# A change to a kernel

A Trainium2 kernel in raw Bass. Each change is traced through the code before it is run; then its result is given, and at the end why.

## The inputs

From the reference program:

~~~python
D_MODEL = 2048
BATCH = 1
SEQ = 512
DEPTH = 1
DEC_BATCH = 8
DEC_SEQ = 8
PAST_LEN = 512
PAGE_SIZE = 128
N_HEADS = 8
HEAD_DIM = 128
D_ATT = N_HEADS * HEAD_DIM
N_KV_HEADS = 2
GROUP = N_HEADS // N_KV_HEADS
IDX_HEADS = 16
IDX_DIM = 64
TOPK_MAX = 256
D_CONV = 1024
CONV_WIDTH = 31
N_META = 16
Q_BLOCK = 128
N_BRANCH = 2
DEEPNORM_ALPHA = (2.0 * DEPTH) ** 0.25
DEEPNORM_BETA = (8.0 * DEPTH) ** -0.25
LN_EPS = 1e-5
NEG = -1e30
IN_SPLITS = (D_ATT, N_KV_HEADS * HEAD_DIM, N_KV_HEADS * HEAD_DIM, IDX_HEADS * IDX_DIM, IDX_DIM,
             IDX_HEADS, D_ATT, 2 * D_CONV, D_CONV, N_BRANCH * D_MODEL)
D_IN = sum(IN_SPLITS)
kernel_name = 'dsa_conformer_gated_hybrid_step'
_drawn_inputs = setup_inputs
def setup_inputs(seed: int = 0) -> dict:
    key = jax.random.key(seed)
    ks = jax.random.split(key, 24)
    n_pages = PAST_LEN // PAGE_SIZE
    n_used = DEC_BATCH * n_pages
    n_phys = (n_used * 5 + 3) // 4
    f32 = jnp.float32
    nrm = lambda k, s: jax.random.normal(k, s, f32)
    page_table = jax.random.permutation(ks[6], n_phys)[:n_used].reshape(DEC_BATCH, n_pages).astype(jnp.int32)
    return {
        'x_prompt': nrm(ks[0], (BATCH, SEQ, D_MODEL)),
        'x_sample': nrm(ks[1], (DEC_BATCH, DEC_SEQ, D_MODEL)),
        'cache_k': nrm(ks[2], (n_phys, PAGE_SIZE, N_KV_HEADS, HEAD_DIM)),
        'cache_v': nrm(ks[3], (n_phys, PAGE_SIZE, N_KV_HEADS, HEAD_DIM)),
        'cache_idx_k': nrm(ks[4], (n_phys, PAGE_SIZE, IDX_DIM)),
        'state_conv': 0.5 * nrm(ks[5], (DEC_BATCH, CONV_WIDTH - 1, D_CONV)),
        'page_table': page_table,
        'meta_tokens': nrm(ks[7], (N_META, D_MODEL)),
        'w_in': nrm(ks[8], (D_MODEL, D_IN)) * D_MODEL ** -0.5,
        'ln_idx_g': 1.0 + 0.05 * nrm(ks[9], (IDX_DIM,)),
        'ln_idx_b': 0.02 * nrm(ks[10], (IDX_DIM,)),
        'w_dw': nrm(ks[11], (CONV_WIDTH, D_CONV)) * CONV_WIDTH ** -0.5,
        'b_dw': 0.02 * nrm(ks[12], (D_CONV,)),
        'ln_conv_g': 1.0 + 0.05 * nrm(ks[13], (D_CONV,)),
        'ln_conv_b': 0.02 * nrm(ks[14], (D_CONV,)),
        'w_att_out': nrm(ks[15], (D_ATT, D_MODEL)) * (D_ATT ** -0.5 * DEEPNORM_BETA),
        'w_conv_out': nrm(ks[16], (D_CONV, D_MODEL)) * (D_CONV ** -0.5 * DEEPNORM_BETA),
        'w_o': nrm(ks[17], (D_MODEL, D_MODEL)) * (D_MODEL ** -0.5 * DEEPNORM_BETA),
        'ln_post_g': 1.0 + 0.05 * nrm(ks[18], (D_MODEL,)),
        'ln_post_b': 0.02 * nrm(ks[19], (D_MODEL,)),
    }
def setup_inputs(seed=0):
    import zlib
    import numpy as np
    out = dict(_drawn_inputs(seed))
    spreads = {}
    factors = {'b_dw': 8.0, 'ln_conv_g': 8.0, 'ln_conv_b': 47.727, 'ln_post_b': 2.917, 'cache_k': 2.939}
    for name, (base, spread) in spreads.items():
        noise = np.random.default_rng([zlib.crc32(name.encode()), seed]).standard_normal(out[name].shape)
        drawn = base * np.exp(spread * noise) if base else spread * noise
        out[name] = __import__('jax').numpy.asarray(drawn.astype(out[name].dtype))
    for name, factor in factors.items():
        out[name] = (out[name] * factor).astype(out[name].dtype)
    return out
~~~

## The kernel

This version passes the check below. Parts that the changes do not touch are left out, as marked.

~~~python
from contextlib import ExitStack
import concourse.bass as bass
import numpy as np
# ... lines 4 to 9 stand in the diff
AX_X = mybir.AxisListType.X
ds = bass.ds
P = 128
D = 2048
SEQ = 512
META = 16
LP = SEQ + META
DB = 8
DS = 8
PAST = 512
PAGES = PAST // P
HEADS, DH, KVH = 8, 128, 2
GROUP = HEADS // KVH
IH, IDIM = 16, 64
DC = 1024
CW = 31
TAIL = CW - 1
ALPHA = 2.0 ** 0.25
EPS = 1e-5
TOK = LP + DB * DS
HALF = TOK // 2
OUTT = slice(META, TOK)
OUTW = TOK - META
OUTH = OUTW // 2
YROWS = [P, P, P, P, OUTW - 4 * P]
IQ0 = P
IQW = TOK - IQ0
KC = D // P
# ... lines 38 to 50 left out
TOP_S = min(256, LS // 4)
# ... lines 52 to 57 stand in the diff
ZA_FIRST = N_CU - N_ZA
N_END = 117
C_OF = N_IQ
# ... lines 61 to 84 left out
        at = 4 * P + r if r < LAST else PAST + r % DS
# ... lines 86 to 102 left out
LANDED = landed_after()
def build(nc, x_prompt, x_sample, cache_k, cache_v, cache_idx_k, state_conv, page_table,
# ... lines 105 to 112 left out
    def at(name, shape, dt, offset):
        return nc.alloc_sbuf_tensor_at(name, shape, dt, offset=base + offset)
# ... lines 115 to 120 stand in the diff
    w_extra = at("w_extra", [P, 2, D], F32R, (TILES + 2) * D * 4)
    W0 = 2 * XB
    BL = KC * P * 4
# ... lines 124 to 129 stand in the diff
    qT = at("qT", [P, 8, TOK], F32, B0)
    iqT = at("iqT", [P, 8, TOK], F32, B0 + HB)
    zc = at("zc", [P, 8, TOK], F32, B0 + HB)
    vpage = at("vpage", [P, 4, PAGES, 2 * DH], F32, B0 + HB)
# ... lines 134 to 141 stand in the diff
    w_last = at("w_last", [P, 2, SHALF], F32, R0 + 5760)
    kv = at("kv", [P, TILES, 2 * KVH * DH], F32, R0 + 7104)
    v_new = at("v_new", [DS, DB // 2, KVH * DH], F32, R0 + 7104)
# ... lines 145 to 152 left out
    tmp_gate = at("tmp_gate", [P, 2, OUTW], F32, S0 + 7264)
# ... lines 154 to 167 left out
    U = at("U", [P, 8, UW], F32, R0)
    tmp_lin = at("tmp_lin", [P, 2, TOK], F32, R0 + 27584)
    tmp_tanh = at("tmp_tanh", [P, 2, TOK], F32, R0 + 27584 + 4736)
# ... lines 171 to 177 left out
    M0 = B0 + 2 * XB
# ... lines 179 to 190 left out
    c_sum = at("c_sum", [P, TOK], F32, M0 + 3488 + 2368)
    c_rstd = at("c_rstd", [P, TOK], F32, M0 + 3488 + 4736)
    tailT = at("tailT", [P, 8, TAIL + DB * DS], F32, M0 + 3488 + 4736)
# ... lines 194 to 199 stand in the diff
    wcol = small[:, 48:56]
# ... lines 201 to 206 left out
    ymv = small[:, 112:114]
# ... lines 208 to 213 stand in the diff
        def sem(name):
            return ctx.enter_context(nc.semaphore(name))
        x_here = [sem(f"x_here{i}") for i in range(10)]
# ... lines 217 to 222 stand in the diff
        dw_here = sem("dw_here")
        pages_here = sem("pages_here")
        raw_here = [sem("raw_here0"), sem("raw_here1")]
        hi_ready = sem("hi_ready")
        lo_ready = sem("lo_ready")
        block_used = sem("block_used")
        xhi_ready = sem("xhi_ready")
        slice_used = sem("slice_used")
        xlo_ready = sem("xlo_ready")
        kvT_out = sem("kvT_out")
        kvT_ready = sem("kvT_ready")
# ... lines 234 to 241 left out
        tile_taken = sem("tile_taken")
# ... lines 243 to 300 left out
        conv_summed = sem("conv_summed")
# ... lines 302 to 339 left out
        def w_cols(c0, k0=0, kn=KC, width=P, w=w_in):
# ... lines 341 to 349 left out
        HEAD_UNITS = 3 * IH
# ... lines 351 to 356 left out
        unit_bank = [(4, 5, 6, 7, 1, 3)[u % 6] for u in range(HEAD_UNITS)]
# ... lines 358 to 367 left out
        Y_BANK = 4
# ... lines 369 to 375 left out
            return [(h0 + j, before + j, j // per, (j % per) * 2 * P) for j in range(nh)]
# ... lines 377 to 382 stand in the diff
            def buffer_free(n):
                sp.wait_ge(hi_ready, n - 1)
                sp.wait_ge(lo_ready, n - 1)
            def load_rows(n, w, k0, c0):
                if n >= 2:
                    buffer_free(n)
                sp.dma_start(raw[:, n % 2, :].rearrange("p (k c) -> p k c", k=4),
                             w[k0 * P:(k0 + 4) * P, c0:c0 + 512].rearrange("(k p) c -> p k c", p=P)
                             ).then_inc(raw_here[n % 2], 16)
# ... lines 392 to 532 left out
            def branch_pair(i):
                for b in range(2):
                    n = N_BR + 2 * i + b
                    buffer_free(n)
                    for c, w in ((0, w_att_out), (1, w_conv_out)):
                        sp.dma_start(raw[:, n % 2, c * DC:(c + 1) * DC].rearrange("p (k c) -> p k c", k=8),
                                     w[:, (2 * i + b) * P:(2 * i + b + 1) * P].rearrange("(k p) c -> p k c", p=P)
                                     ).then_inc(raw_here[n % 2], 16)
# ... lines 541 to 548 stand in the diff
                for g, dst in ((0, gate0), (1, gate1)):
# ... lines 550 to 555 left out
            sp.wait_ge(block_used, N_WO)
# ... lines 557 to 579 left out
        def _(pool):
            steps = [0]
            def link(ins):
                steps[0] += 1
                ins.then_inc(pool_step, 1)
                pool.wait_ge(pool_step, steps[0])
            def split_lo(n, buf, width=KC * P):
                pool.wait_ge(hi_ready, n + 1)
                nc.gpsimd.tensor_tensor(wlo[:, buf, 0:width], raw[:, buf, 0:width],
                                        whi[:, buf, 0:width].bitcast(F32), ALU.subtract).then_inc(lo_ready, 1)
            for k in range(8):
# ... lines 591 to 594 left out
                else:
                    pool.wait_ge(hi_ready, n + 1)
                nc.gpsimd.tensor_tensor(wlo[:, n, c], raw[:, n, c], whi[:, n, c].bitcast(F32), ALU.subtract
# ... lines 598 to 614 stand in the diff
                t, lin, q = tmp_tanh[:, s, OUTT], tmp_lin[:, s, OUTT], qT[:, j, OUTT]
                link(nc.gpsimd.tensor_tensor(t, t, lin, ALU.mult))
                link(nc.gpsimd.tensor_tensor(t, t, lin, ALU.add))
                pool.wait_ge(s_o_taken, 2)
                nc.gpsimd.tensor_tensor(q, q, t, ALU.mult).then_inc(za_used, 1)
            def silu_zc(n, j):
                pool.wait_ge(tile_taken, n - C_OF + 3)
# ... lines 622 to 624 left out
                nc.gpsimd.tensor_tensor(lin, t, lin, ALU.add).then_inc(zc_done, 1)
            def sum_conv(k):
                pool.wait_ge(conv_done, k + 1)
                sums = c_sum[:, LP:TOK].rearrange("p (b t) -> p b t", b=DB)
                before, before_s = c_sum[:, META:LP], sums
                if k == 1:
                    before, before_s = U[:, 0, TAIL + META:EXT], sample_cols(U, 0)[:, :, TAIL:]
# ... lines 632 to 652 stand in the diff
                                    ALU.subtract).then_inc(lo_ready, 1)
            src, dst = (N_END - 1) % 2, N_END % 2
# ... lines 655 to 660 left out
        def _(act):
            def split_hi(n, buf, landed, width=KC * P, first=False):
                act.wait_ge(raw_here[buf], landed)
                if not first:
                    act.wait_ge(block_used, n - 1)
                nc.scalar.activation(whi[:, buf, 0:width], raw[:, buf, 0:width], ACT.Copy).then_inc(hi_ready, 1)
            def tile_ps(b, width=OUTH):
                return ps[:, 2 * b:2 * b + 2, 0:width]
            def pairs(a):
                return a.rearrange("p (h t) -> p h t", h=2)
# ... lines 671 to 683 stand in the diff
                if k < 8:
                    n, q = divmod(k, 4)
                    c = slice(512 * q, 512 * q + 512)
                    act.wait_ge(first_here[3 * n + q] if q < 3 else raw_here[n], 16)
                    nc.scalar.activation(whi[:, n, c], raw[:, n, c], ACT.Copy
# ... lines 689 to 711 stand in the diff
                    act.wait_ge(idx_out, u + 1)
                    if u >= 8:
                        act.wait_ge(relu_used, u - 7)
# ... lines 715 to 721 stand in the diff
            nc.scalar.activation(ikiw[0:ROWS[4], 4, :], ps[0:ROWS[4], 5, 320:400], ACT.Copy).then_inc(ikiw_ready, 1)
            next_hi(N_IQ)
# ... lines 724 to 733 left out
            nc.scalar.activation(ikT2[:, 0:512], ps[:, 7, :], ACT.Copy).then_inc(turned_taken, 1)
            act.wait_ge(turned, 2)
            nc.scalar.activation(ikT2[:, 512:LP], ps[:, 4, 0:LAST], ACT.Copy)
            nc.scalar.activation(ik_new[:, :], ps[:, 4, LAST:80], ACT.Copy).then_inc(turned_taken, 1)
            take_iq(2)
            for g in range(5):
                take_units(UNITS_BY[g], UNITS_BY[g] + 2)
                next_hi(N_IQ + 3 + g)
                take_units(UNITS_BY[g] + 2, UNITS_BY[g + 1])
                take_iq(3 + g)
            take_units(UNITS_BY[5], HEAD_UNITS)
            for q in range(8):
                n = N_Q + q
                next_hi(n)
                if q == 0:
                    act.wait_ge(relu_used, HEAD_UNITS)
                    act.wait_ge(idx_stored, 16 * 6)
                if q == 1:
# ... lines 752 to 761 left out
                if q == PROD_PAIRS + 1:
                    act.wait_ge(sums_out, PRODS)
                    s4 = bias[0:SROWS, bias_at[4] + PAD:]
                    nc.scalar.activation(s4[:, 0:512], ps[0:SROWS, 6, :], ACT.Copy).then_inc(last_scored, 1)
# ... lines 766 to 777 stand in the diff
                if 1 <= s <= GROUPS:
# ... lines 779 to 815 left out
            def exps(s):
# ... lines 817 to 823 left out
                if s == S_LAST:
                    act.wait_ge(last_max, 1)
                    nc.scalar.activation(probs_last[:, :], probs_last[:, :], ACT.Exp, bias=neg_max[:, 0:1],
                                         accum_out=exp_sum[:, 0:1]).then_inc(last_exp, 1)
                if s in (S_NEW[1], S_NEW[3]):
                    half = S_NEW.index(s) // 2
                    for g in range(KVH):
                        act.wait_ge(s_max, 2 * half + g + 1)
                        nc.scalar.activation(scores_s[:, g, 0:LS], scores_s[:, g, 0:LS], ACT.Exp,
                                             bias=neg_max[:, g:g + 1], accum_out=exp_sum[:, g:g + 1]).then_inc(s_exp, 1)
            for s in range(PAIRS):
# ... lines 835 to 841 stand in the diff
                            store_biases()
                        if s == GROUPS - 1:
                            load_biases_last()
                        if s == S_LAST:
# ... lines 846 to 897 stand in the diff
                                         ps[0:TAIL + DB * DS, 6:8, :], ACT.Copy).then_inc(tail_ready, 1)
            def normed(j):
# ... lines 900 to 903 left out
                nc.scalar.activation(tmp_lin[:, b, META:LP], U[:, j, TAIL + META:EXT], ACT.Identity,
                                     scale=half_g[:, j:j + 1], bias=half_b[:, j:j + 1])
                nc.scalar.activation(tmp_lin[:, b, LP:TOK].rearrange("p (b t) -> p b t", b=DB),
                                     sample_cols(U, j)[:, :, TAIL:], ACT.Identity,
                                     scale=half_g[:, j:j + 1], bias=half_b[:, j:j + 1]).then_inc(lin_ready, 1)
                act.wait_ge(lin_ready, j + 1)
# ... lines 910 to 929 stand in the diff
                    nc.scalar.activation(c_rstd[:, OUTT], c_sum[:, OUTT], ACT.Sqrt).then_inc(std_ready, 1)
# ... lines 931 to 939 stand in the diff
                    act.wait_ge(c_ready, k - 7)
                nc.scalar.activation(xhi[:, k, OUTT], qT[:, k, OUTT] if k < 8 else zc[:, k - 8, OUTT], ACT.Copy
                                     ).then_inc(xhi_ready, 1)
# ... lines 943 to 972 left out
        def _(dve):
            steps = [0]
            def link(ins):
                steps[0] += 1
                ins.then_inc(dve_step, 1)
                dve.wait_ge(dve_step, steps[0])
            link(nc.vector.memset(ones[:, :], 1.0 / DC))
            dve.sem_inc(ones_ready, 1)
            link(nc.vector.memset(mv, 1.0))
            for k in range(KC):
# ... lines 983 to 988 stand in the diff
                r = ROWS[t]
                link(nc.vector.bn_stats(st[0:r, 6 * t:6 * t + 6], ikiw[0:r, t, 0:IDIM]))
                link(nc.vector.bn_aggr(mv[0:r, 2 * t:2 * t + 2], st[0:r, 6 * t:6 * t + 6]))
            var = mv.rearrange("p (t c) -> p t c", c=2)[:, :, 1]
            nc.vector.tensor_scalar(var, var, EPS, None, ALU.add).then_inc(ik_var, 1)
# ... lines 994 to 1232 left out
            for j in range(8):
                row, new = U[:, j, :], sample_cols(U, j)[:, :, TAIL:]
# ... lines 1235 to 1248 left out
            for j in range(8):
                row, new = U[:, j, :], sample_cols(U, j)[:, :, TAIL:]
# ... lines 1251 to 1254 left out
                if j >= 1:
# ... lines 1256 to 1262 stand in the diff
            def low_mixed(j):
                dve.wait_ge(mhi_ready, j + 1)
                nc.vector.tensor_tensor(mlo[:, j, :], m_tmp[:, j % 2, 0:SEQ], mhi[:, j, 0:SEQ].bitcast(F32),
                                        ALU.subtract).then_inc(mlo_ready, 1)
                nc.vector.tensor_tensor(mboth[:, j, DB * DS:], m_tmp[:, j % 2, SEQ:], mhi[:, j, SEQ:].bitcast(F32),
                                        ALU.subtract).then_inc(mlo_ready, 1)
# ... lines 1269 to 1317 left out
        def _(pe):
# ... lines 1319 to 1348 left out
            def tile_block(buf, bank, k0=0, kn=KC, t0=META, width=OUTH, each=None):
                w = [t[:, buf, :].rearrange("p (k c) -> p k c", k=KC) for t in (whi, wlo)]
                for k in range(k0, k0 + kn):
                    for half in range((TOK - t0) // width):
                        for m, (b, x) in enumerate(((0, xhi), (0, xlo), (1, xhi))):
                            ins = mm(ps[:, bank + half, 0:width], w[b][:, k, :],
                                     x[:, k, t0 + half * width:t0 + (half + 1) * width],
                                     start=(k == k0 and m == 0), stop=(k == k0 + kn - 1 and m == 2))
# ... lines 1357 to 1369 stand in the diff
            def tiles(n0, count, **cols):
                turns = count // 4
# ... lines 1372 to 1380 left out
            for n in range(4):
                w = [t[:, n % 2, :].rearrange("p (k c) -> p k c", k=4) for t in (whi, wlo)]
                for k in range(4):
# ... lines 1384 to 1397 left out
                    pe.wait_ge(xlo_ready, 4 * n + k + 1)
                    for c in range(2 * KVH):
                        for m, (b, x) in enumerate(((0, xhi), (0, xlo), (1, xhi))):
                            for half in range(2):
# ... lines 1402 to 1419 stand in the diff
                for c in range(2 * KVH):
# ... lines 1421 to 1426 left out
            for t in range(TILES):
# ... lines 1428 to 1434 stand in the diff
            pe.wait_ge(kv_ready, TILES)
# ... lines 1436 to 1443 left out
            def idx_units(u0, u1):
                for u in range(u0, u1):
                    h, i = head_units[u]
                    n = (i + 1) * P
                    half = slice(64 * (h % 2), 64 * (h % 2) + 64)
# ... lines 1449 to 1454 stand in the diff
            pe.wait_ge(turned_taken, 2)
# ... lines 1456 to 1638 left out
            tiles(N_G2 + 4, 2)
            one_tile(N_BR - 2, 0)
# ... lines 1641 to 1647 stand in the diff
                                 x[:, k, META + half * OUTH:META + (half + 1) * OUTH],
                                 start=(k % 8 == 0 and m == 0), stop=(k % 8 == 7 and m == 2))
            ins.then_inc(block_used, 1)
            def branch(n, buf, o):
                block_ready(n)
                tile_block(buf, o, 0, 8)
                tile_block(buf, o + 2, 8, 8).then_inc(block_used, 1)
            pe.wait_ge(tile_taken, N_BR - C_OF + 2)
# ... lines 1656 to 1666 left out
            for t in Y_ORDER:
                rows_block(N_END - 3, (N_END - 3) % 2, mhi, mlo, 4, False, False, y_out, ready=(t == 0), some=(t,),
                           bank=Y_BANK)
# ... lines 1670 to 1706 left out
~~~

## The check

Each version is built for the chip and then run in the instruction-level simulator with its race detector on. The run must end, and the outputs must be finite and agree with the reference within bounds. A version can fail by a data race, a semaphore race, a deadlock, NaN or inf, wrong values, a read of memory that it has not written, or a refusal by the build. The simulator fills memory that was never written with NaN and refuses most reads of bytes that still belong to an earlier tile.

## Change 1, to the kernel above

~~~diff
--- before.py
+++ after.py
@@ -4,6 +4,8 @@
 from concourse import mybir
 F32 = mybir.dt.float32
 F32R = mybir.dt.float32r
+F16 = mybir.dt.float16
+BF16 = mybir.dt.bfloat16
 I32 = mybir.dt.int32
 ALU = mybir.AluOpType
 ACT = mybir.ActivationFunctionType
@@ -52,6 +54,11 @@
 EXT = TAIL + LP
 UW = EXT + DB * (TAIL + DS)
 N_KV, N_IK, N_IQ, N_Q, N_GT, N_ZA, N_CU, N_Z2, N_G2, N_BR, N_WO = 0, 4, 5, 13, 21, 45, 47, 71, 77, 85, 101
+EXP_MASK = 127 << 23
+EXP_ONE = 2.0 ** 23
+MARGIN = 2
+SCALE_UP = 2.0 ** (77 - MARGIN)
+SCALE_DOWN = 2.0 ** (50 + MARGIN)
 CHUNKS = 8
 CU_STEP = 3
 N_TAIL = N_G2 - 2
@@ -115,6 +122,7 @@
     XB = KC * TOK * 4
     xhi = at("xhi", [P, KC, TOK], F32R, 0)
     xlo = at("xlo", [P, KC, TOK], F32R, XB)
+    x16 = at("x16", [P, KC, 2, TOK], F16, 0)
     y = at("y", [P, TILES, D], F32, 0)
     post_g = at("post_g", [P, D], F32, TILES * D * 4)
     post_b = at("post_b", [P, D], F32, (TILES + 1) * D * 4)
@@ -124,6 +132,10 @@
     raw = at("raw", [P, 2, KC * P], F32, W0)
     whi = at("whi", [P, 2, KC * P], F32R, W0 + 2 * BL)
     wlo = at("wlo", [P, 2, KC * P], F32R, W0 + 4 * BL)
+    whi16 = at("whi16", [P, 2, KC * P], F16, W0 + 2 * BL)
+    wlo16 = at("wlo16", [P, 2, KC * P], F16, W0 + 4 * BL)
+    squares = at("squares", [P, KC * P], BF16, W0 + 3 * BL)
+    scaled = at("scaled", [P, KC * P], F32, W0 + 5 * BL)
     B0 = W0 + 6 * BL
     HB = 8 * TOK * 4
     xn = at("xn", [P, KC, TOK], F32, B0)
@@ -134,8 +146,11 @@
     dist_c = at("dist_c", [P, 2 * LP], F32, B0 + HB)
     idx_kT = at("idx_kT", [P, DB // 2, PAST], F32, B0 + HB + 4224)
     relus = at("relus", [P, 8, 4 * P], F32, B0)
-    idx_gb = at("idx_gb", [P, 2, IDIM], F32, B0 + 17408)
     R0 = B0 + 2 * HB
+    idx_gb = at("idx_gb", [P, 2, IDIM], F32, R0 + 6272)
+    ikw = at("ikw", [P, 2, KC * 80], F32R, R0 + 7104)
+    x_squares = at("x_squares", [P, KC, TOK], BF16, R0 + 17344)
+    first_squares = at("first_squares", [P, KC * P], BF16, R0 + 17344)
     kT = at("kT", [P, KVH, TOK], F32, R0)
     ik_new = at("ik_new", [P, DB * DS], F32, R0 + 4736)
     iq_last = at("iq_last", [P, IH // 2 * LAST], F32, R0 + 5248)
@@ -194,6 +209,10 @@
     yst = at("yst", [P, TILES, 24], F32, M0 + 3488 + 4736)
     m_tmp = at("m_tmp", [P, 2, OUTW], F32, M0 + 3488)
     ident = cst[:, C_ID:C_ID + P]
+    ones16 = at("ones16", [P, P], BF16, M0 + 11680)
+    few32 = at("few32", [P, 18], F32, M0 + 11936)
+    few16 = at("few16", [P, 4], BF16, M0 + 12032)
+    fewint = at("fewint", [P, 4], I32, M0 + 12064)
     st = small[:, 0:30]
     mv = small[:, 30:40]
     rs = small[:, 40:45]
@@ -208,6 +227,12 @@
     y_rstd = small[:, 114:119]
     wait_carrier = small[:, 124:125]
     wcol_last = small[:, 125:127]
+    w_sq, w_sq16 = few32[:, 0:2], few16[:, 0:2]
+    w_norm, w_scale, w_back = few32[:, 2:4], few32[:, 4:6], few32[:, 6:8]
+    x_sq, x_sq16 = few32[:, 8:9], few16[:, 2:3]
+    x_norm, x_scale, x_back = few32[:, 9:10], few32[:, 10:11], few32[:, 11:12]
+    w_half = fewint[:, 0:1]
+    x_half, x_inverse = fewint[:, 2:3], fewint[:, 3:4]
     with ExitStack() as ctx:
         ps_t = ctx.enter_context(nc.psum_tensor("ps", [P, 8 * 512], F32))
         ps = ps_t[:, :].rearrange("p (b n) -> p b n", b=8)
@@ -217,6 +242,11 @@
         ones_ready = sem("ones_ready")
         first_here = [sem(f"first_here{i}") for i in range(6)]
         first_hi = sem("first_hi")
+        squares_step = sem("squares_step")
+        x_norm_here = sem("x_norm_here")
+        norm_here = sem("norm_here")
+        scale_step = sem("scale_step")
+        x_scale_ready = sem("x_scale_ready")
         first_lo = sem("first_lo")
         consts_here = sem("consts_here")
         consts2_here = sem("consts2_here")
@@ -377,6 +407,15 @@
         def sample_cols(a, j):
             v = a[:, j, EXT:UW] if isinstance(j, int) else a[:, ds(j, 1), EXT:UW].rearrange("p a w -> p (a w)")
             return v.rearrange("p (b w) -> p b w", b=DB)
+        def norm_slot(n):
+            return (n - N_IQ) % 2
+        def norm_col(n):
+            return ps[:, 2 * norm_slot(n), 511:512]
+        def squares_at(n):
+            return 2 * (n - N_IQ) + 4
+        HALF_AT, SCALE_AT, SCALED_AT, INVERSE_AT, BACK_AT = 1, 2, 3, 4, 5
+        def scale_at(n, step):
+            return 5 * (n - N_IQ) + step
         block = ctx.enter_context(nc.Block())
         @block.sync
         def _(sp):
@@ -541,8 +580,8 @@
             branch_pair(0)
             for s in gate_stored:
                 sp.wait_ge(s, 16 * 16)
-            sp.wait_ge(xhi_ready, 2 * KC)
-            sp.wait_ge(xlo_ready, 2 * KC)
+            sp.wait_ge(xhi_ready, 3 * KC)
+            sp.wait_ge(xlo_ready, 3 * KC)
             for i in range(8):
                 if i:
                     branch_pair(i)
@@ -598,17 +637,44 @@
                                         ).then_inc(first_lo if q < 3 else lo_ready, 1)
             for n in range(2, N_IK):
                 split_lo(n, n % 2)
-            split_lo(N_IK, 0, KC * 80)
-            with pool.Fori(0, (N_Q + 2 - N_IQ) // 2) as i:
-                for b in range(2):
-                    split_lo(N_IQ + b + i * 2, (N_IQ + b) % 2)
+            pool.wait_ge(hi_ready, N_IK + 1)
+            nc.gpsimd.tensor_tensor(ikw[:, 1, :], raw[:, 0, 0:KC * 80], ikw[:, 0, :].bitcast(F32), ALU.subtract
+                                    ).then_inc(lo_ready, 1)
+            def split_scaled(n, times):
+                slot, buf = norm_slot(n), n % 2
+                scale, back = w_scale[:, slot:slot + 1], w_back[:, slot:slot + 1]
+                pool.wait_ge(norm_here, n - N_IQ + 1)
+                nc.gpsimd.tensor_scalar(w_half, w_norm[:, slot:slot + 1].bitcast(I32), 2.0 ** -24, None, ALU.mult
+                                        ).then_inc(scale_step, 1)
+                pool.wait_ge(scale_step, scale_at(n, HALF_AT))
+                nc.gpsimd.tensor_scalar(scale.bitcast(I32), w_half, -EXP_ONE, (204 - MARGIN) * EXP_ONE, ALU.mult, ALU.add
+                                        ).then_inc(scale_step, 1)
+                pool.wait_ge(scale_step, scale_at(n, SCALE_AT))
+                pool.wait_ge(lo_ready, n)
+                if n == N_IQ:
+                    pool.wait_ge(block_used, N_IK)
+                nc.gpsimd.tensor_scalar(scaled[:, :], raw[:, buf, :], scale, None, ALU.mult).then_inc(scale_step, 1)
+                pool.wait_ge(scale_step, scale_at(n, SCALED_AT))
+                pool.wait_ge(hi_ready, n + 1)
+                nc.gpsimd.tensor_tensor(wlo16[:, buf, :], scaled[:, :], whi16[:, buf, :], ALU.subtract
+                                        ).then_inc(lo_ready, 1)
+                pool.wait_ge(tile_taken, n - C_OF + 1)
+                nc.gpsimd.tensor_scalar(back.bitcast(I32), w_half, EXP_ONE, (50 + MARGIN) * EXP_ONE, ALU.mult, ALU.add
+                                        ).then_inc(scale_step, 1)
+                pool.wait_ge(scale_step, scale_at(n, INVERSE_AT))
+                nc.gpsimd.tensor_scalar(back, back, times, x_back, ALU.mult, ALU.mult).then_inc(scale_step, 1)
+            pool.wait_ge(x_scale_ready, 1)
+            for n in range(N_IQ, N_Q):
+                split_scaled(n, 1.0)
+            for n in range(N_Q, N_Q + 3):
+                split_scaled(n, DH ** -0.5)
             pool.wait_ge(relu_used, HEAD_UNITS)
             pool.wait_ge(hi_ready, N_Q + 3)
             nc.gpsimd.memset(qT[:, :, 0:META], 0.0).then_inc(q_cleared, 1)
-            with pool.Fori(0, (N_ZA - N_Q - 2) // 2) as i:
-                for b in range(2):
-                    split_lo(N_Q + 2 + b + i * 2, (N_Q + b) % 2)
-            split_lo(N_ZA, N_ZA % 2)
+            for n in range(N_Q + 3, N_GT):
+                split_scaled(n, DH ** -0.5)
+            for n in range(N_GT, N_ZA + 1):
+                split_scaled(n, 0.5)
             def silu_za(n, j):
                 pool.wait_ge(tile_taken, n - C_OF + 3)
                 s = j % 2
@@ -632,21 +698,24 @@
                 nc.gpsimd.tensor_tensor(c_sum[:, META:LP], before, U[:, k, TAIL + META:EXT], ALU.add)
                 link(nc.gpsimd.tensor_tensor(sums, before_s, sample_cols(U, k)[:, :, TAIL:], ALU.add))
             sum_after = {N_CU + CU_STEP * k + (9 if k < CHUNKS - 1 else 8): k for k in range(1, CHUNKS)}
-            for n in range(N_ZA, N_G2):
-                split_lo(n + 1, (n + 1) % 2)
-                if n in sum_after:
-                    sum_conv(sum_after[n])
-                if n == N_CU + CU_STEP * (CHUNKS - 1) + 8:
-                    pool.sem_inc(conv_summed, 1)
+            def silu(n):
                 path, j = kind_at(n)
                 if path == "za":
                     silu_za(n, j)
                 if path == "zc":
                     silu_zc(n, j)
-            with pool.Fori(0, (N_BR - N_G2) // 2) as i:
-                for b in range(2):
-                    split_lo(N_G2 + 1 + b + i * 2, (N_G2 + 1 + b) % 2)
-            for n in range(N_BR + 1, N_END - 2):
+            for n in range(N_ZA, N_G2):
+                split_scaled(n + 1, 0.5)
+                if n in sum_after:
+                    sum_conv(sum_after[n])
+                if n == N_CU + CU_STEP * (CHUNKS - 1) + 8:
+                    pool.sem_inc(conv_summed, 1)
+                if n > N_ZA:
+                    silu(n - 1)
+            silu(N_G2 - 1)
+            for n in range(N_G2 + 1, N_BR):
+                split_scaled(n, 0.5)
+            for n in range(N_BR, N_END - 2):
                 split_lo(n, n % 2)
             pool.wait_ge(hi_ready, N_END - 1)
             nc.gpsimd.tensor_tensor(w_extra[:, 1, :], raw[:, (N_END - 2) % 2, :], w_extra[:, 0, :].bitcast(F32),
@@ -671,13 +740,31 @@
             def flat(a, j, cols=OUTT):
                 return pairs(a[:, j, cols]) if isinstance(j, int) else \
                     a[:, ds(j, 1), cols].rearrange("p a (h t) -> p (a h) t", h=2)
-            def each_pair(n0, count, take):
-                with act.Fori(0, count // 2) as i:
-                    for b in range(2):
-                        n = n0 + b
-                        split_hi(n + 1 + i * 2, (n + 1) % 2, LANDED[n + 1] + i * 16)
-                        act.wait_ge(block_used, n + 1 + i * 2)
-                        take(i, b)
+            def square(n, out=squares):
+                slot = norm_slot(n)
+                act.wait_ge(raw_here[n % 2], LANDED[n])
+                nc.scalar.activation(out[:, :], raw[:, n % 2, :], ACT.Square, accum_out=w_sq[:, slot:slot + 1]
+                                     ).then_inc(squares_step, 1)
+                act.wait_ge(squares_step, squares_at(n) - 1)
+                nc.scalar.activation(w_sq16[:, slot:slot + 1], w_sq[:, slot:slot + 1], ACT.Copy).then_inc(squares_step, 1)
+            def take_norm(n):
+                slot = norm_slot(n)
+                nc.scalar.activation(w_norm[:, slot:slot + 1], norm_col(n), ACT.Copy).then_inc(norm_here, 1)
+            def scaled_hi(n):
+                slot = norm_slot(n)
+                act.wait_ge(block_used, n - 1)
+                act.wait_ge(scale_step, scale_at(n, SCALE_AT))
+                nc.scalar.activation(whi16[:, n % 2, :], raw[:, n % 2, :], ACT.Copy, scale=w_scale[:, slot:slot + 1]
+                                     ).then_inc(hi_ready, 1)
+            def tile_done(n):
+                if n + 2 < N_BR and n != N_ZA:
+                    square(n + 2)
+                act.wait_ge(block_used, n + 1)
+                if n + 2 < N_BR:
+                    take_norm(n + 2)
+                act.wait_ge(scale_step, scale_at(n, BACK_AT))
+            def back(n):
+                return w_back[:, norm_slot(n):norm_slot(n) + 1]
             for k in range(KC):
                 act.wait_ge(x_here[k if k < 8 else 6 + k // 4], 16)
                 nc.scalar.activation(xhi[:, k, :], xn[:, k, :], ACT.Copy).then_inc(xhi_ready, 1)
@@ -689,23 +776,43 @@
                                          ).then_inc(first_hi if q < 3 else hi_ready, 1)
             split_hi(2, 0, LANDED[2])
             split_hi(3, 1, LANDED[3])
-            split_hi(4, 0, LANDED[4], KC * 80)
+            act.wait_ge(raw_here[0], LANDED[N_IK])
+            nc.scalar.activation(ikw[:, 0, :], raw[:, 0, 0:KC * 80], ACT.Copy).then_inc(hi_ready, 1)
+            nc.scalar.activation(x_squares[:, :, :], xn[:, :, :], ACT.Square, accum_out=x_sq).then_inc(squares_step, 1)
+            act.wait_ge(squares_step, 1)
+            nc.scalar.activation(x_sq16, x_sq, ACT.Copy).then_inc(squares_step, 1)
+            square(N_IQ, first_squares)
             for c in range(2 * KVH):
                 if c < 2 * KVH - 1:
                     act.wait_ge(kvT_out, c + 1)
-                else:
+                if c == 0:
+                    nc.scalar.activation(x_norm, ps[:, 1, 511:512], ACT.Copy).then_inc(x_norm_here, 1)
+                    take_norm(N_IQ)
+                if c == 2 * KVH - 1:
                     act.wait_ge(block_used, N_IK)
                 dst = kT[:, c, :] if c < KVH else vT[:, c - KVH, :]
                 nc.scalar.activation(pairs(dst), ps[:, 2 * c:2 * c + 2, 0:HALF], ACT.Copy).then_inc(kvT_ready, 1)
             act.wait_ge(kvT_ready, 2 * KVH)
             act.sem_inc(tile_taken, 2)
-            split_hi(5, 1, LANDED[5])
+            scaled_hi(N_IQ)
+            act.wait_ge(x_scale_ready, 1)
+            def halved_x(k0, k1):
+                for k in range(k0, k1):
+                    if k < KC - 1:
+                        act.wait_ge(slice_used, k + 1)
+                    nc.scalar.activation(x16[:, k, 0, :], xn[:, k, :], ACT.Copy, scale=x_scale).then_inc(xhi_ready, 1)
+            halved_x(0, 2)
+            square(N_IQ + 1)
+            halved_x(2, 10)
             act.wait_ge(block_used, N_IK + 1)
+            take_norm(N_IQ + 1)
             nc.scalar.activation(pairs(ikiwT[:, :]), ps[0:80, 2:4, 0:HALF], ACT.Copy).then_inc(ikiwT_ready, 1)
+            halved_x(10, KC)
             scale = (IDIM ** -0.5) * (IH ** -0.5)
             def take_iq(j):
-                act.wait_ge(block_used, N_IQ + j + 1)
-                nc.scalar.activation(iqT[:, j, IQ0:TOK], ps[:, 2 * (j % 2), 0:IQW], ACT.Copy).then_inc(tile_taken, 1)
+                tile_done(N_IQ + j)
+                nc.scalar.activation(iqT[:, j, IQ0:TOK], ps[:, 2 * (j % 2), 0:IQW], ACT.Copy, scale=back(N_IQ + j)
+                                     ).then_inc(tile_taken, 1)
             def take_units(u0, u1):
                 for u in range(u0, u1):
                     n = (head_units[u][1] + 1) * P
@@ -715,7 +822,7 @@
                     nc.scalar.activation(relus[:, u % 8, 0:n], ps[:, unit_bank[u], 0:n], ACT.Relu, scale=scale
                                          ).then_inc(relu_ready, 1)
             def next_hi(n):
-                split_hi(n + 1, (n + 1) % 2, LANDED[n + 1])
+                scaled_hi(n + 1)
             act.wait_ge(ikiw_out, 1)
             nc.scalar.activation(ikiw[:, 0:4, :], ps[:, 5, 0:320].rearrange("p (t c) -> p t c", t=4), ACT.Copy
                                  ).then_inc(ikiw_ready, 1)
@@ -766,12 +873,13 @@
                     nc.scalar.activation(s4[:, 512:], ps[0:SROWS, 7, P:P + LAST], ACT.Copy).then_inc(last_scored, 1)
                 if q == 7:
                     nc.scalar.activation(v_hi[:, :, :], kv[:, 0:4, KVH * DH:], ACT.Copy).then_inc(v_hi_ready, 1)
-                act.wait_ge(block_used, n + 1)
-                nc.scalar.activation(flat(qT, q), tile_ps(q % 2), ACT.Copy, scale=DH ** -0.5).then_inc(tile_taken, 1)
+                tile_done(n)
+                nc.scalar.activation(flat(qT, q), tile_ps(q % 2), ACT.Copy, scale=back(n)).then_inc(tile_taken, 1)
             def take_gate(i, b):
                 if i:
                     act.wait_ge(gate_stored[b], i * 16)
-                nc.scalar.activation(pairs(tmp_gate[:, b, :]), tile_ps(b), ACT.Tanh, scale=0.5).then_inc(tile_taken, 1)
+                nc.scalar.activation(pairs(tmp_gate[:, b, :]), tile_ps(b), ACT.Tanh, scale=back(N_GT + b)
+                                     ).then_inc(tile_taken, 1)
                 act.wait_ge(tile_taken, N_GT - C_OF + b + 3 + i * 2)
                 act.dma_start(gates[i * 2 + b], tmp_gate[:, b, :]).then_inc(gate_stored[b], 16)
             def before_pair(s):
@@ -835,7 +943,7 @@
                 before_pair(s)
                 for b in range(2):
                     n = N_GT + 2 * s + b
-                    split_hi(n + 1, (n + 1) % 2, LANDED[n + 1])
+                    next_hi(n)
                     if b == 1:
                         exps(s)
                         if s == 1:
@@ -846,52 +954,53 @@
                             load_biases(0)
                         if s == S_NEW[1]:
                             load_biases(1)
-                    act.wait_ge(block_used, n + 1)
+                    tile_done(n)
                     take_gate(s, b)
             before_pair(PAIRS)
-            split_hi(N_ZA + 1, (N_ZA + 1) % 2, LANDED[N_ZA + 1])
+            next_hi(N_ZA)
+            square(N_ZA + 2)
             for t in gate_stored:
                 act.wait_ge(t, 16 * PAIRS)
             act.wait_ge(s_o_out, 2)
-            def take_za(j, b):
+            def take_za(j, b, back):
                 s = j % 2
                 if j >= 2:
                     act.wait_ge(za_used, j - 1)
-                nc.scalar.activation(flat(tmp_lin, s), tile_ps(b), ACT.Copy, scale=0.5)
-                nc.scalar.activation(flat(tmp_tanh, s), tile_ps(b), ACT.Tanh, scale=0.5).then_inc(tile_taken, 1)
-            def take_ga(j, b):
+                nc.scalar.activation(flat(tmp_lin, s), tile_ps(b), ACT.Copy, scale=back)
+                nc.scalar.activation(flat(tmp_tanh, s), tile_ps(b), ACT.Tanh, scale=back).then_inc(tile_taken, 1)
+            def take_ga(j, b, back):
                 if j == 0:
                     act.wait_ge(state_taken, 4)
                 row = U[:, j, :]
-                nc.scalar.activation(row[:, TAIL:TAIL + HALF], ps[:, 2 * b, 0:HALF], ACT.Copy, scale=0.5)
-                nc.scalar.activation(row[:, TAIL + HALF:EXT], ps[:, 2 * b + 1, 0:LP - HALF], ACT.Copy, scale=0.5)
+                nc.scalar.activation(row[:, TAIL:TAIL + HALF], ps[:, 2 * b, 0:HALF], ACT.Copy, scale=back)
+                nc.scalar.activation(row[:, TAIL + HALF:EXT], ps[:, 2 * b + 1, 0:LP - HALF], ACT.Copy, scale=back)
                 nc.scalar.activation(sample_cols(U, j)[:, :, TAIL:],
                                      ps[:, 2 * b + 1, LP - HALF:HALF].rearrange("p (b t) -> p b t", b=DB),
-                                     ACT.Copy, scale=0.5).then_inc(tile_taken, 1)
-            def take_gb(j, b):
-                nc.scalar.activation(pairs(zc[:, j, :]), tile_ps(b, HALF), ACT.Tanh, scale=0.5).then_inc(tile_taken, 1)
-            def take_zc(j, b):
+                                     ACT.Copy, scale=back).then_inc(tile_taken, 1)
+            def take_gb(j, b, back):
+                nc.scalar.activation(pairs(zc[:, j, :]), tile_ps(b, HALF), ACT.Tanh, scale=back).then_inc(tile_taken, 1)
+            def take_zc(j, b, back):
                 act.wait_ge(tailT_ready, j + 1)
                 if j >= 2:
                     act.wait_ge(zc_done, j - 1)
                 else:
                     act.wait_ge(za_used, CHUNKS - 1 + j)
-                nc.scalar.activation(flat(zc, j), tile_ps(b), ACT.Copy, scale=0.5)
-                nc.scalar.activation(flat(tmp_tanh, j % 2), tile_ps(b), ACT.Tanh, scale=0.5).then_inc(tile_taken, 1)
+                nc.scalar.activation(flat(zc, j), tile_ps(b), ACT.Copy, scale=back)
+                nc.scalar.activation(flat(tmp_tanh, j % 2), tile_ps(b), ACT.Tanh, scale=back).then_inc(tile_taken, 1)
             for n in range(N_ZA, N_G2):
                 if n > N_ZA:
-                    split_hi(n + 1, (n + 1) % 2, LANDED[n + 1])
-                act.wait_ge(block_used, n + 1)
+                    next_hi(n)
+                tile_done(n)
                 path, j = kind_at(n)
                 b = (n - N_ZA) % 2
                 if path == "za":
-                    take_za(j, b)
+                    take_za(j, b, back(n))
                 elif path == "ga":
-                    take_ga(j, b)
+                    take_ga(j, b, back(n))
                 elif path == "gb":
-                    take_gb(j, b)
+                    take_gb(j, b, back(n))
                 else:
-                    take_zc(j, b)
+                    take_zc(j, b, back(n))
                 if n == N_TAIL:
                     act.wait_ge(tail_out, 1)
                     nc.scalar.activation(u_tail[0:TAIL + DB * DS, :].rearrange("p (h c) -> p h c", h=2),
@@ -910,20 +1019,23 @@
                 nc.scalar.activation(U[:, j, OUTT], tmp_lin[:, b, OUTT], ACT.Tanh).then_inc(tanh_ready, 1)
             def take_late_gate(j):
                 b = j % 2
-                nc.scalar.activation(flat(tmp_tanh, b), tile_ps(b), ACT.Tanh, scale=0.5).then_inc(tile_taken, 1)
+                nc.scalar.activation(flat(tmp_tanh, b), tile_ps(b), ACT.Tanh, scale=back(N_G2 + j)).then_inc(tile_taken, 1)
                 act.wait_ge(tile_taken, N_G2 + j - C_OF + 3)
                 act.dma_start(gates[GT1 + j], tmp_tanh[:, b, OUTT]).then_inc(gate_stored[b], 16)
             act.wait_ge(zc_done, 8)
             for j in range(N_BR - N_G2):
                 n = N_G2 + j
-                split_hi(n + 1, (n + 1) % 2, LANDED[n + 1])
+                if n + 1 < N_BR:
+                    next_hi(n)
+                else:
+                    split_hi(n + 1, (n + 1) % 2, LANDED[n + 1])
                 for k in {4: (0, 1, 2), 5: (3, 4, 5), 6: (6, 7)}.get(j, ()):
                     normed(k)
                 b = j % 2
                 if j >= 2:
                     act.wait_ge(gate_stored[b], (GT1 + j) // 2 * 16)
                 if j < N_BR - N_G2 - 1:
-                    act.wait_ge(block_used, n + 1)
+                    tile_done(n)
                     take_late_gate(j)
                 if j == 3:
                     act.wait_ge(std_in, 1)
@@ -931,9 +1043,9 @@
                     act.wait_ge(tail_stored, 16 * (1 + DB))
             for k in range(KC):
                 if k < KC - 1:
-                    act.wait_ge(slice_used, k + 1)
+                    act.wait_ge(slice_used, KC + k)
                 else:
-                    act.wait_ge(block_used, N_BR)
+                    tile_done(N_BR - 1)
                     take_late_gate(N_BR - N_G2 - 1)
                     split_hi(N_BR + 1, (N_BR + 1) % 2, LANDED[N_BR + 1])
                 if k >= 8:
@@ -983,6 +1095,19 @@
                 dve.wait_ge(xhi_ready, k + 1)
                 nc.vector.tensor_tensor(xlo[:, k, :], xn[:, k, :], xhi[:, k, :].bitcast(F32), ALU.subtract
                                         ).then_inc(xlo_ready, 1)
+            link(nc.vector.memset(ones16[:, :], 1.0))
+            dve.sem_inc(ones_ready, 1)
+            dve.wait_ge(x_norm_here, 1)
+            link(nc.vector.tensor_scalar(x_half, x_norm.bitcast(I32), 1, EXP_MASK,
+                                         ALU.logical_shift_right, ALU.bitwise_and))
+            link(nc.vector.tensor_scalar(x_inverse, x_half, EXP_MASK, None, ALU.bitwise_xor))
+            link(nc.vector.tensor_scalar(x_back, x_half.bitcast(F32), SCALE_DOWN, None, ALU.mult))
+            link(nc.vector.tensor_scalar(x_scale, x_inverse.bitcast(F32), SCALE_UP, None, ALU.mult))
+            dve.sem_inc(x_scale_ready, 1)
+            for k in range(KC):
+                dve.wait_ge(xhi_ready, KC + k + 1)
+                nc.vector.scalar_tensor_tensor(x16[:, k, 1, :], xn[:, k, :], x_scale, x16[:, k, 0, :],
+                                               ALU.mult, ALU.subtract).then_inc(xlo_ready, 1)
             dve.wait_ge(ikiw_ready, 2)
             dve.wait_ge(dw_here, 16 * 3)
             for t in range(TILES):
@@ -1256,7 +1381,7 @@
                     branch_input(j - 1)
             branch_input(7)
             for k in range(KC):
-                dve.wait_ge(xhi_ready, KC + k + 1)
+                dve.wait_ge(xhi_ready, 2 * KC + k + 1)
                 src = qT[:, k, OUTT] if k < 8 else zc[:, k - 8, OUTT]
                 nc.vector.tensor_tensor(xlo[:, k, OUTT], src, xhi[:, k, OUTT].bitcast(F32), ALU.subtract
                                         ).then_inc(xlo_ready, 1)
@@ -1357,13 +1482,33 @@
                     if each is not None and k < k0 + kn - 1:
                         ins.then_inc(each, 1)
                 return ins
+            def halves_block(buf, bank, t0=META, width=OUTH, each=None, here=None):
+                w = [t[:, buf, :].rearrange("p (k c) -> p k c", k=KC) for t in (whi16, wlo16)]
+                for k in range(KC):
+                    if here is not None:
+                        pe.wait_ge(here, KC + k + 1)
+                    for half in range((TOK - t0) // width):
+                        for m, (b, x) in enumerate(((0, 0), (0, 1), (1, 0))):
+                            ins = mm(ps[:, bank + half, 0:width], w[b][:, k, :],
+                                     x16[:, k, x, t0 + half * width:t0 + (half + 1) * width],
+                                     start=(k == 0 and m == 0), stop=(k == KC - 1 and m == 2))
+                    if each is not None and k < KC - 1:
+                        ins.then_inc(each, 1)
+                return ins
+            def sum_squares(n0, i=0):
+                slot = norm_slot(n0)
+                pe.wait_ge(squares_step, squares_at(n0) + i * 4)
+                return mm(norm_col(n0), ones16[:, :], w_sq16[:, slot:slot + 1], start=True, stop=True)
             def one_tile(n0, b, i=0, **cols):
                 n = n0 + b
                 block_ready(n + i * 2)
                 pe.wait_ge(tile_taken, n - C_OF + 1 + i * 2)
                 if isinstance(n0, int) and N_CU <= n < N_G2 and kind_at(n)[0] in ("ga", "gb"):
                     cols = dict(t0=0, width=HALF)
-                tile_block(n % 2, 2 * b, **cols).then_inc(block_used, 1)
+                ins = halves_block(n % 2, 2 * b, **cols)
+                if n0 + b + 2 < N_BR:
+                    ins = sum_squares(n + 2, i)
+                ins.then_inc(block_used, 1)
             def tile_pair(n0, i, **cols):
                 for b in range(2):
                     one_tile(n0, b, i, **cols)
@@ -1402,18 +1547,25 @@
                                 ins = mm(ps[:, 2 * c + half, 0:HALF], w[b][:, k, c * DH:(c + 1) * DH],
                                          x[:, 4 * n + k, half * HALF:(half + 1) * HALF],
                                          start=(n == 0 and k == 0 and m == 0), stop=(n == 3 and k == 3 and m == 2))
+                        if n == 3 and k == 3 and c == 0:
+                            pe.wait_ge(ones_ready, 2)
+                            pe.wait_ge(squares_step, 2)
+                            mm(ps[:, 1, 511:512], ones16[:, :], x_sq16, start=True, stop=True)
+                            ins = sum_squares(N_IQ)
                         if n == 3 and k == 3 and c < 2 * KVH - 1:
                             ins.then_inc(kvT_out, 1)
                 ins.then_inc(block_used, 1)
             block_ready(N_IK)
             pe.wait_ge(kvT_ready, KVH)
-            w = [t[:, 0, 0:KC * 80].rearrange("p (k c) -> p k c", k=KC) for t in (whi, wlo)]
+            w = [ikw[:, b, :].rearrange("p (k c) -> p k c", k=KC) for b in range(2)]
             for k in range(KC):
                 for m, (b, x) in enumerate(((0, xhi), (0, xlo), (1, xhi))):
                     for half in range(2):
                         ins = mm(ps[0:80, 2 + half, 0:HALF], w[b][:, k, :], x[:, k, half * HALF:(half + 1) * HALF],
                                  start=(k == 0 and m == 0), stop=(k == KC - 1 and m == 2))
-            ins.then_inc(block_used, 1)
+                if k < KC - 1:
+                    ins.then_inc(slice_used, 1)
+            sum_squares(N_IQ + 1).then_inc(block_used, 1)
             pe.wait_ge(consts_here, 16)
             pe.wait_ge(kvT_ready, 2 * KVH)
             def turn_kv(t):
@@ -1428,7 +1580,7 @@
                 ins = nc.tensor.transpose(ps[0:ROWS[t], 5, 80 * t:80 * t + 80], ikiwT[:, t * P:t * P + ROWS[t]],
                                           cst[0:80, C_ID:C_ID + 80])
             ins.then_inc(ikiw_out, 1)
-            one_tile(N_IQ, 0, t0=IQ0, width=IQW)
+            one_tile(N_IQ, 0, t0=IQ0, width=IQW, here=xlo_ready)
             for t in range(2, TILES):
                 turn_kv(t)
             one_tile(N_IQ, 1, t0=IQ0, width=IQW)
@@ -1449,6 +1601,8 @@
                     pe.wait_ge(tile_taken, h // 2 + 1 + 2)
                     if unit_after[u]:
                         pe.wait_ge(relu_ready, unit_after[u])
+                    if unit_bank[u] == 2:
+                        pe.wait_ge(norm_here, N_Q + 1 - N_IQ + 1)
                     mm(ps[:, unit_bank[u], 0:n], iqT[half, h // 2, i * P:(i + 1) * P], ikT2[half, 0:n],
                        start=True, stop=True).then_inc(idx_out, 1)
             one_tile(N_IQ + 2, 0, t0=IQ0, width=IQW)
@@ -1641,7 +1795,7 @@
             one_tile(N_BR - 2, 1, each=slice_used)
             block_ready(N_BR)
             for k in range(KC):
-                pe.wait_ge(xlo_ready, KC + k + 1)
+                pe.wait_ge(xlo_ready, 2 * KC + k + 1)
                 for m, (b, x) in enumerate(((whi, xhi), (whi, xlo), (wlo, xhi))):
                     for half in range(2):
                         ins = mm(ps[:, 4 + 2 * (k // 8) + half, 0:OUTH], b[:, 1, k * P:(k + 1) * P],
~~~

### Trace

1. Hunks in order.
 - Imports F16 and BF16; adds EXP_*/SCALE_* constants.
 - Buffers: `x16` over `xhi`; `whi16`, `wlo16`, `squares`, `scaled` over the split buffers; `idx_gb` moved to R0+6272; `ikw`, `x_squares`, `first_squares` in R0; `ones16`, `few32`, `few16`, `fewint` above M0+11680.
 - Semaphores: `squares_step`, `x_norm_here`, `norm_here`, `scale_step`, `x_scale_ready`; helpers `norm_slot`, `squares_at`, `scale_at`.
 - SP: final counts become 3*KC.
 - Pool: `split_scaled`, loops unrolled, `silu` one trip later.
 - ACT: `square`, `take_norm`, `scaled_hi`, `tile_done`, `halved_x`; evacuation scales become `back`.
 - DVE: x scale and x16 low halves.
 - PE: `halves_block`, `sum_squares` into column 511 of banks 0, 1, 2; `ikw`; shifted waits.

2. Overlays. TOK=592, XB=37888, BL=8192. An `x16[:, k]` row is 2·592·2=2368 bytes, the same as `xhi[:, k]`. `whi16` is 2·2048·2=8192 bytes, only the old buffer 0; `squares` (4096) sits in old `whi[:,1]`, `wlo16` in old `wlo[:,0]`, `scaled` (8192) in old `wlo[:,1]`. `ikw` is 10240 bytes at R0+7104, ending at 17344, where `x_squares` (18944) ends at 36288, below M0=R0+37888. The small tiles end at M0+12080=212784 bytes, 208 below 208 KiB; `base` is not printed, so that total cannot be closed.

3. Does `halved_x` overwrite `xhi` still in use? PE increments `slice_used` for k=0..14 after both halves of the N_IK products, and ACT waits k+1. k=15 follows `act.wait_ge(block_used, N_IK + 1)`. DVE's old reads precede PE's `xlo_ready`. DVE writes half 1 after `xhi_ready` KC+k+1, and PE waits `pe.wait_ge(here, KC + k + 1)` on `xlo_ready`. Closed.

4. Is xn alive long enough? `relus` and `iqT` overwrite it, but `take_iq(0)` waits block 5, which required every DVE half. Units follow iq tiles. `idx_gb` left that region. `kv` overwrites `ikw` only after `turn_kv`, queued behind the N_IK matmuls on PE, whose matmuls complete in program order.

5. Weight buffers, n=5: `scaled_hi` waits `block_used` 4, so blocks 0..3 have left `whi`; Pool waits `block_used` N_IK before `scaled`. First `square` into `squares` (n=6) comes after the c=3 wait of 4. Middle n=30: `scaled_hi` waits 29, freeing slot 28; the low write follows `hi_ready` 31. `scaled` is protected by `lo_ready >= n`. Last n=84, then `split_hi(85)` writes `whi[:,1]`, free of `squares` after n=84's square; `split_hi(86)` writes over both `whi16` slots after `tile_done(84)`, so `block_used` 85. Pool's low 85 writes over `scaled`, read by its own low 84; between them Pool waits `scale_step` INVERSE, raised by a later Pool instruction on the same partitions, and each Q7 core finishes its share first. Closed.

6. Raw slots: `buffer_free(n)` waits hi and lo n-1. The square of n-2 is awaited on ACT through `squares_step` before its hi, and `scaled` is awaited before its lo. N_IK still adds one to each.

7. Counts. `squares_step`: two for x, then two per n, so `squares_at(5)`=4 and `squares_at(84)`=162; `square(47)` is moved before the n=45 trip, hence `n != N_ZA`. In a loop, n rises by 2i and the wait by 4i. `scale_step`: five per n, `scale_at(5,2)`=2. `xhi_ready` ends at 48; late DVE, PE and SP waits use 2*KC+k+1 and 3*KC. Late `slice_used`: 15 earlier, so k=0 waits 16, which is KC+0. These agree.

8. Small scalars. `w_norm` of n is rewritten after Pool's SCALE step of n-2, awaited by `scaled_hi(n-2)`. `w_half` has one slot, but n's INVERSE is awaited before n+1. `back` slot: Pool waits `tile_taken` n-C_OF+1, exactly tile n-2 taken (2 seeded plus one each).

9. PSUM. Widths are 464, 288 or 296, so column 511 is free. `sum_squares(n+2)` runs after tile n's group stopped in bank 2·slot; per the Trainium skill's PSUM page `start` clears only status bits, not data. ACT takes the norm before the `tile_taken` that admits tile n+2. In the kv loop, banks 0 and 1 have stopped for c=0 before the two norm matmuls, and kvT_out 1 follows them. `unit_bank == 2` waits `norm_here` 10, the norm of n=14. Operands are SBUF and no GpSimd instruction touches PSUM.

10. Numbers. The sum of x squares is about 1.2e6, exponent field 147. Shift and mask give 73, xor gives 54, times 2^75 gives 4; back is 2^-54·2^52=1/4. For w, about 128: h near 67, scale field 202-67=135 (256), back field 119 (1/256). Whichever way h rounds, both derive from it. Norms times scale stay near 4400 and 2900, under fp16's top. Products of fp16 halves carry about 22 bits. `times` is 1, DH^-0.5 or 0.5 as each old evacuation had.

11. Deadlock? Tile n now needs `square(n+2)`, issued by ACT in `tile_done(n)`; an ACT wait earlier on PE work queued behind tile n would close a cycle. At N_ZA the square stands before the `s_o_out` wait, which avoids just that. Pool: `split_scaled(n+1)` needs norm n+1 from `tile_done(n-1)`, hi n+1 from `next_hi(n)`, and tile n-1 taken, all before ACT's take of n. `silu(n-1)` then follows, so `za_used` and `zc_done` can be met even by adjacent tiles. The q loop's `sums_out`, `before_pair` and `take_units` waits depend on PE order in lines left out; no printed line puts those behind the tile.

12. Startup: ACT's `square(5)` precedes kvT c=0 and needs load 5, which waits hi and lo 4. Those wait on blocks 0 and 1 only, while PE asks `squares_step` 4 at the end of n=3. `square(6)` needs load 6, after hi and lo of N_IK, which `ikw` frees from the wait for `block_used` 3. No cycle. `ones_ready` 2 comes from DVE before its x_norm wait.

13. Weighing: all printed counts and overlays agree. The riskiest new access is PE's dependence on squares issued late by ACT, closed at N_ZA by `square(N_ZA + 2)`; the hidden PE order and the tight top of SBUF remain as doubt. The forecast is a pass, with deadlock as the nearest alternative.

Verdict before the run: it passes the check (chance of passing: 68 in 100).

### Result

The version passed the check. It also gave the right result on a Trainium2 chip.

## Why change 1 passed

A near version failed with a data race:

~~~text
PsumBankConflict: PSUM bank conflict (core 0): Activation READ(ps) and the earlier PE WRITE(ps) both use PSUM bank 4, partitions 0-31, and nothing orders them: the earlier instruction is PE instruction #395 and engine Activation is only synchronized with PE instructions through #388.
Prior Instruction I-8636 :  PE Matmult wait:S[squares_step]>=2 out=[dt.float32@ps_set+2559:[[4096, 128], [1, 1]]] in=[dt.bfloat16@few16_126_set+2:[[4, 128], [1, 1]], dt.bfloat16@ones16_124_set:[[128, 128], [1, 128]]] start_tensor_calc=True stop_tensor_calc=True tile_size=(128, 128) tile_position=(0, 0)  update:S[sums_ready]++1
[cut]
~~~

From that version to this one (the hunks that bear on the fault; 10 others are left out):

~~~diff
--- before.py
+++ after.py
@@ -783,5 +786,8 @@
                 if c < 2 * KVH - 1:
                     act.wait_ge(kvT_out, c + 1)
-                else:
+                if c == 0:
+                    nc.scalar.activation(x_norm, ps[:, 1, 511:512], ACT.Copy).then_inc(x_norm_here, 1)
+                    take_norm(N_IQ)
+                if c == 2 * KVH - 1:
                     act.wait_ge(block_used, N_IK)
                 dst = kT[:, c, :] if c < KVH else vT[:, c - KVH, :]
@@ -1094,6 +1098,6 @@
             link(nc.vector.memset(ones16[:, :], 1.0))
             dve.sem_inc(ones_ready, 1)
-            dve.wait_ge(sums_ready, 1)
-            link(nc.vector.tensor_scalar(x_half, ps[:, 4, 511:512].bitcast(I32), 1, EXP_MASK,
+            dve.wait_ge(x_norm_here, 1)
+            link(nc.vector.tensor_scalar(x_half, x_norm.bitcast(I32), 1, EXP_MASK,
                                          ALU.logical_shift_right, ALU.bitwise_and))
             link(nc.vector.tensor_scalar(x_inverse, x_half, EXP_MASK, None, ALU.bitwise_xor))
@@ -1495,5 +1499,5 @@
                 slot = norm_slot(n0)
                 pe.wait_ge(squares_step, squares_at(n0) + i * 4)
-                mm(norm_col(n0), ones16[:, :], w_sq16[:, slot:slot + 1], start=True, stop=True).then_inc(sums_ready, 1)
+                return mm(norm_col(n0), ones16[:, :], w_sq16[:, slot:slot + 1], start=True, stop=True)
             def one_tile(n0, b, i=0, **cols):
                 n = n0 + b
@@ -1502,7 +1506,8 @@
                 if isinstance(n0, int) and N_CU <= n < N_G2 and kind_at(n)[0] in ("ga", "gb"):
                     cols = dict(t0=0, width=HALF)
-                halves_block(n % 2, 2 * b, **cols).then_inc(block_used, 1)
+                ins = halves_block(n % 2, 2 * b, **cols)
                 if n0 + b + 2 < N_BR:
-                    sum_squares(n + 2, i)
+                    ins = sum_squares(n + 2, i)
+                ins.then_inc(block_used, 1)
             def tile_pair(n0, i, **cols):
                 for b in range(2):
@@ -1543,4 +1548,9 @@
                                          x[:, 4 * n + k, half * HALF:(half + 1) * HALF],
                                          start=(n == 0 and k == 0 and m == 0), stop=(n == 3 and k == 3 and m == 2))
+                        if n == 3 and k == 3 and c == 0:
+                            pe.wait_ge(ones_ready, 2)
+                            pe.wait_ge(squares_step, 2)
+                            mm(ps[:, 1, 511:512], ones16[:, :], x_sq16, start=True, stop=True)
+                            ins = sum_squares(N_IQ)
                         if n == 3 and k == 3 and c < 2 * KVH - 1:
                             ins.then_inc(kvT_out, 1)
@@ -1548,8 +1558,4 @@
             block_ready(N_IK)
             pe.wait_ge(kvT_ready, KVH)
-            pe.wait_ge(ones_ready, 2)
-            pe.wait_ge(squares_step, 2)
-            mm(ps[:, 4, 511:512], ones16[:, :], x_sq16, start=True, stop=True).then_inc(sums_ready, 1)
-            sum_squares(N_IQ)
             w = [ikw[:, b, :].rearrange("p (k c) -> p k c", k=KC) for b in range(2)]
             for k in range(KC):
@@ -1560,6 +1566,5 @@
                 if k < KC - 1:
                     ins.then_inc(slice_used, 1)
-            ins.then_inc(block_used, 1)
-            sum_squares(N_IQ + 1)
+            sum_squares(N_IQ + 1).then_inc(block_used, 1)
             pe.wait_ge(consts_here, 16)
             pe.wait_ge(kvT_ready, 2 * KVH)
~~~

The place likeliest to break is the x norm product. It adds a one-column PSUM write close to where ACT empties the kv products. In the near version `mm(ps[:, 4, 511:512], ones16[:, :], x_sq16, ...)` waited, of ACT's kv copies, only for `pe.wait_ge(kvT_ready, KVH)`, so only c=0 and c=1 were sure to be taken. The c=2 copy reads `ps[:, 2 * c:2 * c + 2, 0:HALF]`, banks 4 and 5.

The message places PE #395 at `ps_set+2559`, which is 4·512+511: bank 4, column 511. ACT was synchronized only through #388. The message does not print ACT's instruction; it is likely the c=2 copy. Columns 0 to 295 and column 511 differ, but the Trainium skill's PSUM page counts a collision by bank and quadrant, whatever the column.

Now both norm products run at `if n == 3 and k == 3 and c == 0`, in banks 1 and 0, once c=0's groups there have stopped. Only after them comes `ins.then_inc(kvT_out, 1)`. ACT passes `act.wait_ge(kvT_out, c + 1)` before it reads `ps[:, 1, 511:512]`, the norm of `N_IQ` and c=0's tile. Later norms follow the same shape: `ins = sum_squares(n + 2, i)` carries `block_used`, and ACT waits on that before it reads either the tile or the norm.

The trace in hindsight. The forecast was right. Step 9 decided it: it places the two norm products after c=0's groups have stopped and before kvT_out 1, and later norms after their tile and before the take that admits the next one. Steps 11 and 12 closed the waits that could have formed cycles. Step 1 is wrong in one detail: `sum_squares` writes through `norm_col` into banks 0 and 2 only, and the bank 1 product is the separate `mm(ps[:, 1, 511:512], ones16[:, :], x_sq16, start=True, stop=True)`. Step 11 rested partly on left-out lines for the PE order behind `sums_out`, `before_pair` and `take_units`; the pass settles that for this build. It also settles step 2's doubt over the unprinted `base`, with 208 bytes counted below 208 KiB.

To carry over. When a small extra matmul is put into a spare PSUM column, check who reads any column of that bank, and that for each such read either PE has waited for it before the extra matmul, or the semaphore the reader already waits on is raised by the extra matmul or a later matmul.
